# A change to a kernel

A Trainium2 kernel in raw Bass. Each change is traced through the code before it is run; then its result is given, and at the end why.

## The inputs

From the reference program:

~~~python
D_MODEL = 1024
BATCH = 1
SEQ = 256
DEPTH = 1
GRID_W = 64
CTX_LEN = 256
D_MIX = D_MODEL
RET_DIM = 64
RET_WIDTH = D_MIX // 2
RET_HEADS = RET_WIDTH // RET_DIM
RWKV_DIM = 64
RWKV_WIDTH = D_MIX - RET_WIDTH
RWKV_HEADS = RWKV_WIDTH // RWKV_DIM
DECAY_LORA = 64
ICLR_LORA = 64
GATE_LORA = 128
CHUNK = 128
CONV_W = 3
N_EXPERTS = 16
EC_CAPACITY = 2
D_EXPERT = D_MODEL
ROPE_BASE = 10000.0
NORM_EPS = 1e-6
RWKV_GN_EPS = 64e-5
RET_COLS = 5 * RET_WIDTH
RWKV_SPLITS = (RWKV_WIDTH, RWKV_WIDTH, RWKV_WIDTH, DECAY_LORA, DECAY_LORA, ICLR_LORA, GATE_LORA, GATE_LORA)
RWKV_COLS = sum(RWKV_SPLITS)
D_IN = RET_COLS + RWKV_COLS
DEPTH_2 = 2
HEAD_DIM = 64
N_MIXERS = 4
GROUP_WIDTH = D_MODEL // N_MIXERS
N_HEADS = GROUP_WIDTH // HEAD_DIM
ROPE_THETA = 10000.0
EPS = 1e-6
Q_BLOCK = 128
NEG_INF = -1e30
NSA_CMP_LEN = 32
NSA_CMP_STRIDE = 16
NSA_SLC_LEN = 64
NSA_TOP_N = 16
NSA_WINDOW = 512
NSA_FORCED_LOCAL = 2
DIFF_HALF = HEAD_DIM // 2
MLSTM_CHUNK = 64
MLSTM_CONV = 4
def setup_inputs(seed=0):
    out = dict(first_inputs(seed))
    for name, value in second_inputs(seed + 1).items():
        if name != "x":
            out[name + "_2"] = value
    return out
def setup_inputs(seed=0):
    import zlib
    import numpy as np
    out = dict(_drawn_inputs(seed))
    spreads = {}
    factors = {'rwkv_lnx_b': 5.495,
     'diff_norm_2': 5.199,
     'mlstm_conv_b_2': 4.265,
     'mlstm_norm_2': 7.881,
     'norm_ffn_2': 3.16,
     'nsa_cmp_pos_2': 3.262}
    for name, (base, spread) in spreads.items():
        noise = np.random.default_rng([zlib.crc32(name.encode()), seed]).standard_normal(out[name].shape)
        drawn = base * np.exp(spread * noise) if base else spread * noise
        out[name] = jnp.asarray(drawn.astype(out[name].dtype))
    for name, factor in factors.items():
        out[name] = (out[name] * factor).astype(out[name].dtype)
    return out
~~~

## The kernel

This version passes the check below. Parts that the changes do not touch are left out, as marked.

~~~python
from contextlib import ExitStack
import numpy as np
import concourse.bass as bass
from concourse import mybir
ALU = mybir.AluOpType
ACT = mybir.ActivationFunctionType
AX = mybir.AxisListType.X
F32 = mybir.dt.float32
P = 128
D = 1024
T = 256
KT = D // P
# ... lines 13 to 17 left out
H = 8
HD = 64
C = 64
# ... lines 21 to 42 left out
        self.t = nc.alloc_sbuf_tensor("arena", [P, words], F32)
# ... lines 44 to 57 left out
    def temp(self, *shape):
        self.high -= int(np.prod(shape))
        assert self.low <= self.high, (self.low, self.high)
        return self.view(self.high, shape)
class WeightStream:
    def __init__(self, nc, arrays):
        self.arrays = arrays
        self.ring = nc.alloc_sbuf_tensor("weight_ring", [P, NB, SLOT], F32)
        self.landed = [nc.alloc_semaphore(f"weights_landed_{i}") for i in range(NB + NX)]
# ... lines 67 to 85 left out
        self.before = [max((m for m in range(n) if place[m] == place[n]), default=-1) for n in range(len(STREAM))]
# ... lines 87 to 107 left out
    def link(instruction):
        instruction.then_inc(sem, 1)
        count[0] += 1
        engine.wait_ge(sem, count[0])
    return link
def partial_modulation(nc, K, bank, cond, w, bias, used):
    for k in range(4):
        if k == 0:
            nc.tensor.matmul(bank[0:32], K.ones[0:1, 0:32], bias, start=True, stop=False, tile_position=(0, 0),
                             skip_group_check=True)
        nc.tensor.matmul(bank[32 * k:32 * k + 32], cond[:, k, :], w[:, k, :], start=(k > 0), stop=False,
                         tile_position=(0, 32 * k), skip_group_check=True)
    for k in range(4, KT):
        s = k - 4
        last = nc.tensor.matmul(bank[32 * s:32 * s + 32], cond[:, k, :], w[:, k, :], start=False, stop=True,
                                tile_position=(0, 32 * s), skip_group_check=True)
# ... lines 124 to 126 left out
def modulate_and_norm(nc, K):
    A, W = K.A, K.W
# ... lines 129 to 141 left out
    root = A.temp(4)
    with nc.cleanup_on_exit():
# ... lines 144 to 160 left out
        with nc.Block() as block:
            @block.sync
            def _(sp):
# ... lines 164 to 166 left out
                sp.dma_start(K.ident, K.dram["ident"]).then_inc(in_small, 16)
# ... lines 168 to 172 left out
            def _(pool):
                nc.gpsimd.memset(K.ones, 1.0).then_inc(ones_set, 1)
                pool.wait_ge(ones_set, 1)
                nc.gpsimd.memset(K.head_ones, 0.0).then_inc(ones_set, 1)
                pool.wait_ge(ones_set, 2)
                for i in range(2):
                    nc.gpsimd.memset(K.head_ones[i * HD:(i + 1) * HD, i * HD:(i + 1) * HD], 1.0).then_inc(ones_set, 1)
            @block.scalar
            def _(act):
# ... lines 182 to 193 left out
                nc.scalar.activation(root, ms, ACT.Sqrt).then_inc(root_ready, 1)
# ... lines 195 to 202 left out
            def _(dve):
                link = chain(dve, dve_step)
                dve.wait_ge(silu_done, 1)
                for s in range(2):
                    ins = nc.vector.tensor_copy(cond[:, :, 16 * s:16 * s + 16],
                                                cT[:, KT * s:KT * s + KT].unsqueeze(2).broadcast_to([P, KT, 16]))
                    ins.then_inc(cond_ready, 1)
                nc.vector.tensor_reduce(K.sel, K.ident.rearrange("p (k i c) -> p i c k", i=2, c=16)[:, :, 0, :], AX,
# ... lines 211 to 214 left out
                link(nc.vector.reciprocal(rstd, root))
# ... lines 216 to 231 left out
            def _(pe):
# ... lines 233 to 235 left out
                def combine(c):
                    pe.wait_ge(part_kept, c + 1)
                    for s in range(2):
                        nc.tensor.matmul(K.ps[:, 2 * c + s, :], K.sel[:, s:s + 1].broadcast_to([P, P]), part[:, c % 2, :],
# ... lines 240 to 250 left out
                for j in range(4):
# ... lines 252 to 254 left out
                    for q in range(2):
# ... lines 256 to 258 left out
                        for k in range(4):
                            last = nc.tensor.transpose(K.ps[:, n % 4, P * k:P * k + P],
                                                       h[:, j, P * (4 * q + k):P * (4 * q + k + 1)], K.ident)
                        last.then_inc(hT_made, 1)
    A.high = top
def project_in(nc, K):
    A, W = K.A, K.W
    K.qT = A.keep(4, T)
    K.kT = A.keep(4, T)
    K.v_tok = A.keep(TT, 512)
    K.kc_tok = A.keep(TT, 512)
    K.vc_tok = A.keep(TT, 512)
    K.gateT = A.keep(4, 2, T)
# ... lines 272 to 282 left out
    for b in range(4):
        jobs.append((3, "T", b, K.gateT[:, b, 0, :], "silu"))
    for b in range(4):
        jobs.append((4, "T", b, K.gateT[:, b, 1, :], "silu"))
# ... lines 287 to 356 left out
                    nc.vector.scalar_tensor_tensor(o[:, :, 0:T - 1], u[:, :, 1:T], w[:, 2:3], o[:, :, 0:T - 1],
                                                   ALU.mult, ALU.add).then_inc(dve_took, 1)
    A.high += KT * 2 * T
def retention(nc, K):
    A = K.A
    top = A.high
    cos, sin, swap = A.temp(T), A.temp(T), A.temp(P)
    decay_f, decay_b = A.temp(H, T), A.temp(H, T)
    q_decay = A.temp(2, 4, T)
    k_decay = A.temp(2, TT, H)
    q_dec = q_decay
# ... lines 368 to 380 stand in the diff
        with nc.Block() as block:
            @block.sync
            def _(sp):
                for dst, name in ((cos, "rope_cos"), (sin, "rope_sin"), (swap, "swap64")):
                    sp.dma_start(dst, K.dram[name]).then_inc(in_rope, 16)
                for dst, name in ((decay_f, "ret_decay_f"), (decay_b, "ret_decay_b"), (q_decay, "ret_q_decay"),
                                  (k_decay, "ret_k_decay")):
                    sp.dma_start(dst, K.dram[name]).then_inc(in_tables, 16)
            @block.gpsimd
            def _(pool):
                nc.gpsimd.memset(eps, EPS).then_inc(eps_set, 1)
            @block.tensor
            def _(pe):
# ... lines 394 to 400 left out
                        for t in range(TT):
                            last = nc.tensor.matmul(K.ps[:, 4 + d, P * b:P * b + P], k_dec[:, d, t, P * b:P * b + P],
                                                    K.vc_tok[:, t, P * b:P * b + P], start=(t == 0), stop=(t == TT - 1))
                    last.then_inc(state_made, 1)
                pe.wait_ge(rotated, 4)
                def scores(b):
                    if b >= 2:
                        pe.wait_ge(masked, 2 * (b - 1))
                    for i in range(2):
                        rows = slice(HD * i, HD * i + HD)
                        for t in range(TT):
                            last = nc.tensor.matmul(K.ps[:, 2 * (b % 2) + i, T * t:T * t + T],
# ... lines 413 to 418 stand in the diff
                    if b < 3:
                        scores(b + 1)
                    if b >= 2:
                        pe.wait_ge(y_used, b - 1)
                    pe.wait_ge(masked, 2 * b + 2)
                    for d in range(2):
                        y = K.ps[:, 4 + b % 2, T * d:T * d + T]
                        nc.tensor.matmul(y, state[:, d, b, :], q_dec[:, d, b, :], start=True, stop=False,
                                         skip_group_check=True)
                        for i in range(2):
                            for t, t0, t1, at in parts[d]:
                                last = nc.tensor.matmul(y[HD * i:HD * i + HD, t0:t1],
                                                        K.v_tok[:, t, P * b + HD * i:P * b + HD * i + HD],
# ... lines 432 to 440 stand in the diff
                for b in range(4):
                    act.wait_ge(y_made, b + 1)
# ... lines 443 to 450 stand in the diff
                link = chain(dve, dve_step)
                dve.wait_ge(in_tables, 64)
                for d in range(2):
                    for t in range(TT):
                        last = nc.vector.tensor_tensor(
                            k_dec[:, d, t, :].rearrange("p (h e) -> p h e", e=HD),
                            K.kc_tok[:, t, :].rearrange("p (h e) -> p h e", e=HD),
                            k_decay[:, d, t, :].unsqueeze(2).broadcast_to([P, H, HD]), ALU.mult)
                        if t == 1:
                            last.then_inc(k_decayed, 1)
                for n in range(4):
# ... lines 462 to 464 left out
                    link(nc.vector.tensor_tensor(turned[:, n % 2, :].rearrange("p (b t) -> p b t", b=2),
                                                 K.ps[:, n, :].rearrange("p (b t) -> p b t", b=2),
                                                 sin.unsqueeze(1).broadcast_to(wide), ALU.mult))
                    link(nc.vector.tensor_tensor(x, x, cos.unsqueeze(1).broadcast_to(wide), ALU.mult))
# ... lines 469 to 471 left out
                for d in range(2):
                    link(nc.vector.tensor_tensor(q_dec[:, d], K.qT, q_decay[:, d], ALU.mult))
                    dve.wait_ge(state_made, d + 1)
                    nc.vector.tensor_tensor(state[:, d], K.ps[:, 4 + d, :].rearrange("p (b v) -> p b v", v=P),
                                            K.head_ones.unsqueeze(1).broadcast_to([P, 4, P]),
                                            ALU.mult).then_inc(state_kept, 1)
                def mask(b):
                    for i in range(2):
                        h = 2 * b + i
                        dve.wait_ge(scored, h + 1)
                        if b >= 2:
                            dve.wait_ge(y_made, b - 1)
                        s = K.ps[:, 2 * (b % 2) + i, :]
                        p = probs[:, b % 2, i]
                        nc.vector.tensor_tensor(p[:, 0, 0:T], s[:, 0:T], decay_f[:, h, :], ALU.mult)
                        nc.vector.tensor_tensor(p[:, 0, T:3 * P], s[:, T + P:2 * T], decay_f[:, h, 0:P], ALU.mult)
# ... lines 488 to 501 stand in the diff
    A.high = top
    A.low = K.after_mixT
def rwkv_constants(nc, K):
    A = K.A
    K.rwkv_low = A.low
    K.w0, K.w2, K.a2 = A.keep(H), A.keep(512), A.keep(512)
    K.g2 = A.keep(2, 512)
    K.vecs = A.keep(3, 4)
    K.dup_vecs = A.keep(3, H)
    K.masks = A.keep(8, C)
    K.reset = A.keep(2, T)
    K.stateT = A.keep(H, HD)
    K.fold = A.keep(HD)
    K.gn_eps = A.keep(1)
    with nc.cleanup_on_exit():
        landed, cleared, folded = K.sem("landed"), K.sem("cleared"), K.sem("folded")
        with nc.Block() as block:
# ... lines 519 to 533 left out
            def _(dve):
                nc.vector.tensor_tensor(K.fold, K.ident[:, 0:HD], K.ident[:, HD:P], ALU.add).then_inc(folded, 1)
def rwkv_prepare_stage(nc, K, s):
    A = K.A
    lat = s == LAT
    K.dup_low = A.low
    K.da, K.db, K.dk, K.dv = (A.keep(H, T) for _ in range(4))
    K.dr = A.keep(H, T) if lat else None
    K.tot = A.keep(4, H)
# ... lines 543 to 550 left out
    spread = lambda i: K.vecs[:, i, :].unsqueeze(2).broadcast_to([P, 4, T])
    pair = lambda x, p: x[:, 2 * p:2 * p + 2, :]
    RATE = float(np.exp(-0.5))
    with nc.cleanup_on_exit():
# ... lines 555 to 563 left out
        with nc.Block() as block:
# ... lines 565 to 583 left out
            def _(pe):
# ... lines 585 to 598 left out
                for i in range(2):
                    last = nc.tensor.matmul(K.ps[:, 2 + i, :], K.head_ones, t[:, 2 * i:2 * i + 2, :],
# ... lines 601 to 603 left out
            def _(act):
                nc.scalar.activation(wl, wl, ACT.Tanh).then_inc(tanhed, 1)
                act.wait_ge(al_made, 1)
                for b in range(4):
                    nc.scalar.activation(iclr[:, b, :], K.ps[:, b // 2, T * (b % 2):T * (b % 2) + T], ACT.Sigmoid,
                                         bias=K.vecs[:, 0, b:b + 1]).then_inc(iclr_ready, 1)
                for h in range(H):
                    act.wait_ge(z_made, h // 2 + 1)
                    nc.scalar.activation(sg[:, h, :], K.ps[:, 4 + h // 2, T * (h % 2):T * (h % 2) + T], ACT.Sigmoid,
                                         bias=K.w0[:, h:h + 1]).then_inc(sg_ready, 1)
# ... lines 614 to 616 left out
                for i in range(2):
                    nc.scalar.activation(t[:, 2 * i:2 * i + 2, :], K.ps[:, 2 + i, :].rearrange("p (b t) -> p b t", t=T),
                                         ACT.Sqrt).then_inc(root_ready, 1)
# ... lines 620 to 630 left out
            def _(dve):
                link = chain(dve, dve_step)
                link(nc.vector.tensor_tensor(kk, k, spread(1), ALU.mult))
# ... lines 634 to 636 left out
                link(nc.vector.reciprocal(t, t))
# ... lines 638 to 642 left out
                link(nc.vector.scalar_tensor_tensor(iclr, iclr, -1.0, spread(2), ALU.add, ALU.mult))
# ... lines 644 to 651 left out
                def sums(p):
# ... lines 653 to 666 left out
                    for j in range(2):
                        link(nc.vector.tensor_tensor(e[hi, j].rearrange("p (c t) -> p c t", t=C),
                                                     by_chunk[hi, j, :, C - 1:C].broadcast_to([HD, 4, C]),
# ... lines 670 to 681 left out
    A.high = top
def rwkv_chunks_stage(nc, K, s):
    A = K.A
    lat = s == LAT
    if lat:
        K.y = A.temp(H, T)
# ... lines 688 to 706 left out
    before = [max((m for m in range(n) if banks[m] == banks[n]), default=-1) for n in range(len(jobs))]
# ... lines 708 to 712 left out
    mask = lambda i, rows: K.masks[rows, i, :].unsqueeze(1).broadcast_to([rows.stop - rows.start, H, C])
# ... lines 714 to 717 left out
    with nc.cleanup_on_exit():
# ... lines 719 to 725 left out
        with nc.Block() as block:
            @block.tensor
            def _(pe):
# ... lines 729 to 731 left out
                def each(bank, *terms, group=range(H)):
                    for h in group:
                        for d in range(2):
                            rows = half[d]
                            for n, (lhs, rhs) in enumerate(terms):
                                last = nc.tensor.matmul(K.ps[rows, bank, HD * h:HD * h + HD], lhs(rows, d, h), rhs(rows, d, h),
                                                        start=n == 0, stop=n == len(terms) - 1, skip_group_check=True)
# ... lines 739 to 743 left out
                square = lambda t: lambda rows, d, h: t[rows, HD * h:HD * h + HD]
                inverse = lambda rows, d, h: tt_wide[rows, h, HD * d:HD * d + HD]
                state = lambda rows, d, h: K.stateT[rows, h, :]
                def prepare(i, name):
# ... lines 748 to 753 left out
                    if name in ("tv", "tb", "tk"):
                        src = {"tv": K.dv, "tb": K.db, "tk": K.dk}[name]
                        last = each(bank, (channels(src, i), lambda rows, d, h: K.ident[rows, rows]))
                    elif name[0] == "w":
                        await_taken(i, f"p{m - 1}{g}" if m else "lt")
                        for h in group:
                            last = nc.tensor.transpose(K.ps[:, bank, P * (h % 4):P * (h % 4) + P], tt_wide[:, h, :], K.ident)
                    elif name[0] == "u":
                        pe.wait_ge(lm_ready, LEVELS * i + m + 1)
                        last = each(bank, (square(lm[:, m % 2]), inverse), group=group)
                    elif name[0] == "p":
                        await_taken(i, f"w{m}{g}")
                        await_taken(i, f"u{m}{g}")
                        last = each(bank, (square(t_sb), square(u)), group=group)
# ... lines 768 to 773 left out
                for what, i, name in order:
# ... lines 775 to 777 left out
                    elif what == "x":
# ... lines 779 to 782 left out
                        each(5, (channels(K.da, i), state), (square(lak[:, par]), square(vt[:, par]))).then_inc(x_made, 1)
                    elif what == "sa":
                        pe.wait_ge(x_taken, i + 1)
                        await_taken(i, f"p{LEVELS - 1}1")
                        each(5, (square(tt[:, par]), square(x))).then_inc(sa_made, 1)
                    else:
                        pe.wait_ge(sa_taken, i + 1)
                        await_taken(i, "tk")
                        each(7, (square(bt[:, par]), square(sa)), (square(kt[:, par]), square(vt[:, par]))).then_inc(s_made, 1)
                        if lat:
# ... lines 793 to 795 left out
                            each(6, (state, channels(K.dr, i)), (square(sa), square(arb[:, par])),
                                 (square(vt[:, par]), square(ark[:, par]))).then_inc(y_made, 1)
# ... lines 798 to 829 left out
            def _(pool):
                nc.gpsimd.memset(tt_wide, 0.0).then_inc(cleared, 1)
                for i in range(NS):
                    pool.wait_ge(took["dve"], ordinal[NP * i + index["l"]])
                    for m in range(LEVELS):
                        if m >= 2:
                            pool.wait_ge(made, made_at(i, f"u{m - 2}1"))
                        nc.gpsimd.tensor_tensor(heads(lm[:, m % 2]), heads(l_sb), mask(m, whole), ALU.mult).then_inc(lm_ready, 1)
            @block.vector
            def _(dve):
                link = chain(dve, dve_step)
                dve.wait_ge(cleared, 1)
                for what, i, name in order:
                    if what == "prepare":
# ... lines 844 to 857 left out
                        elif name == "lt":
                            link(nc.vector.tensor_tensor(heads(t), heads(src), mask(5, whole), ALU.mult))
                            for d in range(2):
                                done = nc.vector.tensor_tensor(diagonal(d), heads(t[half[d]]),
                                                               K.fold[half[d]].unsqueeze(1).broadcast_to([HD, H, C]), ALU.add)
                        elif name == "lak":
                            done = nc.vector.tensor_tensor(heads(lak[:, i % 2]), heads(src), mask(6, whole), ALU.mult)
                        elif name in ("arb", "ark"):
                            dst = (arb if name == "arb" else ark)[:, i % 2]
                            done = nc.vector.tensor_tensor(heads(dst), heads(src), mask(7, whole), ALU.mult)
# ... lines 868 to 876 left out
                    elif what == "state":
# ... lines 878 to 880 left out
                        nc.vector.tensor_tensor(st, st, K.tot[:, i, :].unsqueeze(2).broadcast_to([P, H, HD]),
                                                ALU.mult).then_inc(s_taken, 1)
    A.high = top
    if not lat:
        A.low = K.dup_low
# ... lines 886 to 890 left out
    K.A.high = K.A.t.shape[1]
    rwkv_chunks_stage(nc, K, LAT)
def rwkv_output(nc, K):
    A = K.A
    y = K.y
    g, bonus = K.da, K.db
    sq, root = A.keep(H, T), A.keep(H, T)
    per_head = lambda i: K.dup_vecs[:, i, :].unsqueeze(2).broadcast_to([P, H, T])
    part = lambda ap, n: ap[:, 2 * n:2 * n + 2, :]
    bank = lambda n: K.ps[:, n, :].rearrange("p (h t) -> p h t", t=T)
    with nc.cleanup_on_exit():
        mean_made, centred, squared, var_made, rooted, z_ready, folded, dve_step = (K.sem("o_" + n) for n in (
            "mean_made", "centred", "squared", "var_made", "rooted", "z_ready", "folded", "dve_step"))
        g_made, g_taken = K.sem("o_g_made"), K.sem("o_g_taken")
        prod_ready, bonus_made = K.sem("o_prod_ready"), K.sem("o_bonus_made")
        with nc.Block() as block:
            @block.tensor
            def _(pe):
                for n in range(4):
                    nc.tensor.matmul(bank(n), K.head_ones, part(y, n), start=True, stop=True).then_inc(mean_made, 1)
                for n in range(4):
                    pe.wait_ge(squared, n + 1)
                    nc.tensor.matmul(bank(4 + n), K.head_ones, part(sq, n), start=True, stop=True).then_inc(var_made, 1)
# ... lines 914 to 922 left out
                pe.wait_ge(rooted, 4)
                for n in range(4):
                    pe.wait_ge(prod_ready, n + 1)
                    nc.tensor.matmul(bank(4 + n), K.head_ones, part(bonus, n), start=True, stop=True).then_inc(bonus_made, 1)
# ... lines 927 to 934 left out
            def _(act):
# ... lines 936 to 938 left out
                for n in range(4):
                    act.wait_ge(var_made, n + 1)
                    nc.scalar.activation(part(root, n), bank(4 + n), ACT.Sqrt, bias=K.gn_eps[:, 0:1],
                                         scale=1.0 / HD).then_inc(rooted, 1)
# ... lines 943 to 945 left out
                for n in range(4):
                    act.wait_ge(folded, n + 1)
                    nc.scalar.activation(K.mixT[:, 4 + n, :], K.ps[:, n, 0:T], ACT.Copy)
            @block.vector
            def _(dve):
# ... lines 951 to 964 left out
                for n in range(4):
                    dve.wait_ge(rooted, n + 1)
                    link(nc.vector.reciprocal(part(root, n), part(root, n)))
                    link(nc.vector.tensor_tensor(part(y, n), part(y, n), part(root, n), ALU.mult))
# ... lines 969 to 971 left out
    A.low = K.rwkv_low
    A.high = A.t.shape[1]
def mixers_out(nc, K):
    A, W = K.A, K.W
    K.x = A.keep(TT, D)
    K.gt2 = A.keep(D)
    K.base = A.low
    K.h2 = A.keep(TT, D)
# ... lines 980 to 987 left out
    sums, ms, root = A.temp(6), A.temp(4), A.temp(4)
    with nc.cleanup_on_exit():
# ... lines 990 to 992 left out
        ms_ready, rooted, x_ready, squared = K.sem("ms_ready"), K.sem("rooted"), K.sem("x_ready"), K.sem("squared")
        mod_bank = [0, 1, 6, 7, 0, 1, 2, 3]
        with nc.Block() as block:
# ... lines 996 to 1004 left out
            def _(pe):
# ... lines 1006 to 1014 left out
                def combine(m):
                    pe.wait_ge(part_kept, m + 1)
                    nc.tensor.matmul(K.ps[:, mod_bank[m], :], K.sel[:, 1:2].broadcast_to([P, P]), part[:, m % 2, :],
                                     start=True, stop=True).then_inc(mod_made, 1)
                partial(0, None)
                for m in range(1, 8):
# ... lines 1021 to 1024 left out
                    for n in range(2):
                        w = W.take(pe)
                        for t in range(TT):
                            for k in range(KT):
                                last = nc.tensor.matmul(K.ps[:, 2 + 2 * n + t, :], K.mixT[:, k, P * t:P * t + P],
# ... lines 1030 to 1037 left out
            def _(act):
# ... lines 1039 to 1058 left out
                nc.scalar.activation(root[:, 0:2], ms[:, 0:2], ACT.Sqrt).then_inc(rooted, 1)
# ... lines 1060 to 1064 left out
                nc.scalar.activation(root[:, 2:4], ms[:, 2:4], ACT.Sqrt).then_inc(rooted, 1)
            @block.vector
            def _(dve):
                link = chain(dve, dve_step)
                dve.wait_ge(silued, 1)
                nc.vector.tensor_copy(cond, cT[:, KT:2 * KT].unsqueeze(2).broadcast_to([P, KT, 32])).then_inc(cond_ready, 1)
# ... lines 1071 to 1089 left out
                dve.wait_ge(rooted, 1)
                link(nc.vector.reciprocal(root[:, 0:2], root[:, 0:2]))
                for t in range(TT):
                    link(nc.vector.scalar_tensor_tensor(mix[:, t, :], mix[:, t, :], root[:, t:t + 1], gt1,
# ... lines 1094 to 1097 left out
                dve.wait_ge(rooted, 2)
                link(nc.vector.reciprocal(root[:, 2:4], root[:, 2:4]))
                for t in range(TT):
                    link(nc.vector.scalar_tensor_tensor(K.h2[:, t, :], K.x[:, t, :], root[:, 2 + t:3 + t], g2,
                                                        ALU.mult, ALU.mult))
                    link(nc.vector.tensor_tensor(K.h2[:, t, :], K.h2[:, t, :], sh2, ALU.add))
    A.high = top
def route(nc, K):
    A = K.A
    K.xsT = A.keep(KT, NE * CAP)
    K.scatter = A.keep(NE, T)
# ... lines 1109 to 1117 left out
    spread = A.temp(2, 4, P)
# ... lines 1119 to 1121 left out
    rows = nc.dram_tensor("affinity_rows", (NE, T), F32).ap()
    with nc.cleanup_on_exit():
# ... lines 1124 to 1130 left out
        with nc.Block() as block:
# ... lines 1132 to 1140 left out
            def _(pe):
                for n in range(4):
                    t, q = n // 2, n % 2
                    for k in range(4):
                        c = P * (4 * q + k)
                        last = nc.tensor.transpose(K.ps[:, n, P * k:P * k + P], K.h2[:, t, c:c + P], K.ident)
# ... lines 1147 to 1155 left out
                for t in range(TT):
                    last = nc.tensor.transpose(K.ps[0:NE, 5, P * t:P * t + P], aff[:, t, :], K.ident)
# ... lines 1158 to 1166 left out
                for n in range(8):
# ... lines 1168 to 1170 left out
                    for k in range(4):
                        last = nc.tensor.transpose(K.ps[:, 4 + n % 4, P * k:P * k + P], spread[:, n % 2, k, :], K.ident)
                    last.then_inc(wide_made, 1)
            @block.scalar
            def _(act):
# ... lines 1176 to 1181 left out
                for t in range(TT):
                    nc.scalar.activation(aff[:, t, :], K.ps[:, 4, NE * t:NE * t + NE], ACT.Exp, bias=top8[:, t:t + 1],
# ... lines 1184 to 1196 left out
            def _(dve):
# ... lines 1198 to 1202 left out
                link(nc.vector.reciprocal(total, total))
                nc.vector.tensor_tensor(aff, aff, total.unsqueeze(2).broadcast_to([P, TT, NE]),
# ... lines 1205 to 1207 left out
                for t in range(TT):
# ... lines 1209 to 1215 left out
                    nc.vector.tensor_tensor(sel[:, t, :].rearrange("p (e c) -> p e c", c=CAP),
                                            rank[:, t, :].unsqueeze(2).broadcast_to([P, NE, CAP]),
                                            places.unsqueeze(1).broadcast_to([P, NE, CAP]),
                                            ALU.is_equal).then_inc(sel_ready, 1)
                dve.wait_ge(sel_ready, 2)
                for t in range(TT):
                    link(nc.vector.tensor_tensor(weighted[:, t, :].rearrange("p (e c) -> p e c", c=CAP),
                                                 sel[:, t, :].rearrange("p (e c) -> p e c", c=CAP),
                                                 aff[:, t, :].unsqueeze(2).broadcast_to([P, NE, CAP]), ALU.mult))
                for n in range(8):
# ... lines 1226 to 1229 left out
                    nc.vector.tensor_copy(spread[:, n % 2].rearrange("p e (r c) -> p e r c", c=CAP),
                                          w.unsqueeze(2).broadcast_to([P, 4, 4, CAP])).then_inc(wide_ready, 1)
    A.high = top
def experts(nc, K):
    A, W = K.A, K.W
# ... lines 1235 to 1241 left out
    sums, ms, root = A.temp(4), A.temp(2), A.temp(2)
    with nc.cleanup_on_exit():
# ... lines 1244 to 1246 left out
        ms_ready, rooted, dve_step = K.sem("ms_ready"), K.sem("rooted"), K.sem("dve_step")
        strip = lambda j: slice(CAP * j, CAP * j + CAP)
        with nc.Block() as block:
# ... lines 1250 to 1253 left out
            def _(pe):
# ... lines 1255 to 1261 left out
                for e in range(NE):
# ... lines 1263 to 1265 left out
                    for k in range(KT):
                        for j in range(4):
                            last = nc.tensor.matmul(K.ps[strip(j), 4, :], K.xsT[:, k, CAP * e:CAP * e + CAP],
                                                    ws[j][:, k, :], start=(k == 0), stop=(k == KT - 1),
                                                    skip_group_check=True)
# ... lines 1271 to 1276 left out
                    for c in range(4):
                        last = nc.tensor.transpose(K.ps[:, 5, P * c:P * c + P], gu[:, P * c:P * c + P], K.ident)
# ... lines 1279 to 1285 left out
                    for n in range(2):
                        for i in range(2):
                            for j in range(4):
                                k = 2 * j + i
                                last = nc.tensor.matmul(K.ps[strip(j), 6 + n, :], hidT[:, k // 4, k % 4, :],
                                                        wd[n][:, k, :], start=(i == 0), stop=(i == 1),
                                                        skip_group_check=True)
# ... lines 1293 to 1297 left out
            def _(act):
# ... lines 1299 to 1316 left out
                nc.scalar.activation(root, ms, ACT.Sqrt).then_inc(rooted, 1)
            @block.vector
            def _(dve):
# ... lines 1320 to 1333 left out
                dve.wait_ge(rooted, 1)
                link(nc.vector.reciprocal(root, root))
                for t in range(TT):
                    link(nc.vector.scalar_tensor_tensor(y[:, t, :], y[:, t, :], root[:, t:t + 1], K.gt2,
                                                        ALU.mult, ALU.mult))
                    link(nc.vector.tensor_tensor(K.x[:, t, :], K.x[:, t, :], y[:, t, :], ALU.add))
    A.high = top
    A.low = K.base
def attention_inputs(nc, K, layer):
    A, W = K.A, K.W
    A.low = K.base
    K.zT = A.keep(16, T)
    K.ztok = A.keep(TT, 1280)
    K.zhigh = A.high
    top = A.high
    gain, h, hT = A.temp(D), A.temp(TT, D), A.temp(KT, T)
    sums, ms, root = A.temp(2), A.temp(2), A.temp(2)
# ... lines 1351 to 1353 left out
    with nc.cleanup_on_exit():
        landed, squared, ms_ready, rooted, h_ready = (K.sem(n) for n in (
            "gain_landed", "squared", "ms_ready", "rooted", "h_ready"))
        t_made, t_kept, made, act_took, dve_took, dve_step = (K.sem(n) for n in (
            "t_made", "t_kept", "made", "act_took", "dve_took", "dve_step"))
        with nc.Block() as block:
# ... lines 1360 to 1364 left out
            def _(pe):
                for n in range(4):
                    t, q = n // 2, n % 2
                    pe.wait_ge(h_ready, t + 1)
                    for k in range(4):
                        c = P * (4 * q + k)
                        last = nc.tensor.transpose(K.ps[:, n, P * k:P * k + P], h[:, t, c:c + P], K.ident)
# ... lines 1372 to 1391 left out
            def _(act):
# ... lines 1393 to 1395 left out
                nc.scalar.activation(root, ms, ACT.Sqrt).then_inc(rooted, 1)
# ... lines 1397 to 1406 left out
            def _(dve):
# ... lines 1408 to 1410 left out
                dve.wait_ge(rooted, 1)
                link(nc.vector.reciprocal(root, root))
                dve.wait_ge(landed, 16)
                for t in range(TT):
                    nc.vector.scalar_tensor_tensor(h[:, t, :], K.x[:, t, :], root[:, t:t + 1], gain,
# ... lines 1416 to 1420 left out
    A.high = top
def mixer_preparation(nc, K, layer):
    A = K.A
    zT, ztok = K.zT, K.ztok
    K.qrot = A.keep(2, T)
    K.mq = A.keep(2, 2, T)
    K.kcT = A.keep(16)
    K.vc = A.keep(HD)
    K.gates = A.keep(TT, 12)
    K.fsum = A.keep(TT, 4)
    K.igate = A.keep(TT, 4)
    K.nlam = A.keep(1)
    K.sub_g = A.keep(HD)
    K.head_g = A.keep(256)
# ... lines 1435 to 1457 left out
    with nc.cleanup_on_exit():
# ... lines 1459 to 1464 left out
        with nc.Block() as block:
# ... lines 1466 to 1504 left out
            def _(act):
# ... lines 1506 to 1521 left out
                nc.scalar.activation(fa, fa, ACT.Ln, bias=K.ones[:, 0:1]).then_inc(f_ln, 1)
            @block.vector
            def _(dve):
                link = chain(dve, dve_step)
                def rotate(n):
# ... lines 1527 to 1530 left out
                    link(nc.vector.tensor_tensor(t, K.ps[:, n % 4, :].rearrange("p (b t) -> p b t", b=2),
                                                 sin.unsqueeze(1).broadcast_to(wide), ALU.mult))
                    link(nc.vector.tensor_tensor(dst, src, cos.unsqueeze(1).broadcast_to(wide), ALU.mult))
                    nc.vector.tensor_tensor(dst, dst, t, ALU.add).then_inc(rotated, 1)
                dve.wait_ge(params_in, 16 * len(params))
                for i in range(2):
                    for half in range(2):
                        view = zT[:, 2 + i, 16 * half:16 * half + 240].rearrange("p (n l) -> p l n", l=16)
                        last = nc.vector.tensor_tensor(blocks[:, i, 16 * half:16 * half + 16, :], view,
                                                       pos[:, i, 16 * half:16 * half + 16].unsqueeze(2)
                                                       .broadcast_to([P, 16, 15]), ALU.add)
# ... lines 1542 to 1555 left out
                per_tile = lambda at: gate_b[:, at:at + 4].unsqueeze(1).broadcast_to([P, TT, 4])
# ... lines 1557 to 1575 left out
    A.high = top
def attention(nc, K, layer):
    A = K.A
    zT, ztok = K.zT, K.ztok
    K.o = A.keep(TT, D)
    K.den = A.keep(TT, 4)
    K.em = A.keep(TT, 4)
    top = A.high
    bias = A.temp(2, TT, T)
# ... lines 1585 to 1598 left out
    with nc.cleanup_on_exit():
# ... lines 1600 to 1603 left out
        with nc.Block() as block:
            @block.sync
            def _(sp):
                for dst, name in ((bias, "attn_bias"), (cmp_bias, "cmp_bias"), (cmp_on, "cmp_on")):
                    sp.dma_start(dst, K.dram[name]).then_inc(masks_in, 16)
            @block.tensor
            def _(pe):
                def score(u):
# ... lines 1612 to 1636 left out
                    if kind == "mlstm":
                        for h in range(4):
                            for k in range(t + 1):
                                at = T * (h // 2) + P * k
                                last = nc.tensor.matmul(K.ps[:, 2 + h % 2, at:at + P],
                                                        K.igate[:, k, h:h + 1].broadcast_to([P, P]), K.ident,
                                                        start=True, stop=True)
                    last.then_inc(scored, 1)
                def turn(u):
# ... lines 1646 to 1649 left out
                    for j in range(4):
                        if kind == "cmp":
                            last = nc.tensor.transpose(K.ps[0:16, 4, P * j:P * j + P], scores[:, u % 2, j, 0:16], K.ident)
                        else:
                            for k in range(t + 1):
                                n = (t + 1) * j + k
                                last = nc.tensor.transpose(K.ps[:, 4 + n // 4, P * (n % 4):P * (n % 4) + P],
                                                           scores[:, u % 2, j, P * k:P * k + P], K.ident)
# ... lines 1658 to 1689 left out
            def _(act):
                def exps(u):
# ... lines 1692 to 1694 left out
                    for j in range(heads_of[kind]):
                        s = scores[:, u % 2, j, 0:n]
                        if kind in ("cmp", "mlstm"):
                            last = nc.scalar.activation(s, s, ACT.Exp, bias=nmax[:, u % 2, j:j + 1])
                        else:
                            last = nc.scalar.activation(s, s, ACT.Exp, bias=nmax[:, u % 2, j:j + 1],
# ... lines 1701 to 1723 left out
            def _(dve):
                link = chain(dve, dve_step)
                def maxima(u):
# ... lines 1727 to 1732 left out
                    if kind == "mlstm":
                        src = K.ps[:, 2:4, :].rearrange("p a (b t) -> p (a b) t", t=T)
                        link(nc.vector.scalar_tensor_tensor(s, src[:, :, 0:n], 1.0, bias[:, 0, t, 0:n].unsqueeze(1)
                                                            .broadcast_to([P, 4, n]), ALU.mult, ALU.add))
# ... lines 1737 to 1749 left out
                    else:
                        src, m = src[:, :, 0:n], bias[:, 1 if kind == "dil" else 0, t, 0:n]
                    nc.vector.scalar_tensor_tensor(s, src, scale[kind], m.unsqueeze(1).broadcast_to([P, nh, n]),
# ... lines 1753 to 1755 left out
                def weigh(u):
# ... lines 1757 to 1760 left out
                    if kind == "cmp":
                        link(nc.vector.tensor_tensor(s[:, 0:4, 0:16], s[:, 0:4, 0:16], cmp_on[:, t, :].unsqueeze(1)
                                                     .broadcast_to([P, 4, 16]), ALU.mult))
# ... lines 1764 to 1767 left out
                        link(nc.vector.reciprocal(z[:, u % 2, 0:4], z[:, u % 2, 0:4]))
                        link(nc.vector.tensor_copy(coef[:, u % 2, :].rearrange("p (b a) -> p a b", a=2),
                                                   z[:, u % 2, 0:4].rearrange("p (a b) -> p a b", a=2)))
                    elif kind == "diff":
                        zz = z[:, u % 2]
                        link(nc.vector.reciprocal(zz, zz))
# ... lines 1774 to 1795 left out
                    else:
                        link(nc.vector.reciprocal(z[:, u % 2, 0:4], z[:, u % 2, 0:4]))
# ... lines 1798 to 1800 left out
                def output(u):
# ... lines 1802 to 1812 left out
                    by = c.unsqueeze(2).broadcast_to([P, 4, HD])
# ... lines 1814 to 1830 left out
    A.high = top
def attention_out(nc, K, layer):
    A, W = K.A, K.W
    top = A.high
    sq, den = A.temp(TT, 512), A.temp(TT, 4)
    ss, root = A.temp(TT, 8), A.temp(TT, 8)
    lam_init = 0.8 - 0.6 * float(np.exp(-0.3 * layer))
    ztok, o = K.ztok, K.o
    with nc.cleanup_on_exit():
        ms_ready, rooted, o_ready, t_made, t_kept, made, dve_step = (K.sem(n) for n in (
            "ms_ready", "rooted", "o_ready", "t_made", "t_kept", "made", "dve_step"))
        with nc.Block() as block:
# ... lines 1843 to 1846 left out
            def _(pe):
                pe.wait_ge(o_ready, 1)
                for n in range(4):
                    t, q = n // 2, n % 2
                    for k in range(4):
                        c = P * (4 * q + k)
                        last = nc.tensor.transpose(K.ps[:, n, P * k:P * k + P], o[:, t, c:c + P], K.ident)
                    last.then_inc(t_made, 1)
                pe.wait_ge(t_kept, 4)
                for n in range(2):
                    w = W.take(pe)
                    for t in range(TT):
                        for k in range(KT):
                            last = nc.tensor.matmul(K.ps[:, 4 + 2 * t + n, :], K.mixT[:, k, P * t:P * t + P], w[:, k, :],
# ... lines 1861 to 1867 left out
            def _(act):
                act.wait_ge(ms_ready, 1)
                nc.scalar.activation(root, ss, ACT.Sqrt).then_inc(rooted, 1)
                for n in range(4):
                    t, q = n // 2, n % 2
                    act.wait_ge(t_made, n + 1)
                    nc.scalar.activation(K.mixT[:, 4 * q:4 * q + 4, P * t:P * t + P],
                                         K.ps[:, n, :].rearrange("p (k t) -> p k t", t=P), ACT.Copy).then_inc(t_kept, 1)
            @block.vector
            def _(dve):
# ... lines 1878 to 1882 left out
                link(nc.vector.reciprocal(den, den))
                for t in range(TT):
                    h = heads(o[:, t, 512:768])
                    link(nc.vector.tensor_tensor(h, h, den[:, t, :].unsqueeze(2).broadcast_to([P, 4, HD]), ALU.mult))
# ... lines 1887 to 1890 left out
                dve.wait_ge(rooted, 1)
                link(nc.vector.reciprocal(root, root))
                link(nc.vector.tensor_scalar(root[:, :, 0:4], root[:, :, 0:4], 1.0 - lam_init, None, ALU.mult))
                link(nc.vector.tensor_tensor(ztok[:, :, 768:1024], ztok[:, :, 768:1024],
                                             K.head_g.unsqueeze(1).broadcast_to([P, TT, 256]), ALU.mult))
# ... lines 1896 to 1909 left out
    A.high = top
def feed_forward(nc, K, layer):
    A, W = K.A, K.W
    A.low = K.base
# ... lines 1914 to 1918 left out
    sums, ms, root = A.temp(4), A.temp(4), A.temp(4)
    final_gain = A.temp(D)
    with nc.cleanup_on_exit():
        landed, squared, ms_ready, rooted, h_ready = (K.sem(n) for n in (
# ... lines 1923 to 1926 left out
        with nc.Block() as block:
# ... lines 1928 to 1975 left out
            def _(act):
# ... lines 1977 to 1979 left out
                nc.scalar.activation(root[:, 0:2], ms[:, 0:2], ACT.Sqrt).then_inc(rooted, 1)
# ... lines 1981 to 1990 left out
                if last_layer:
# ... lines 1992 to 1995 left out
                    nc.scalar.activation(root[:, 2:4], ms[:, 2:4], ACT.Sqrt).then_inc(rooted, 1)
            @block.vector
            def _(dve):
# ... lines 1999 to 2001 left out
                dve.wait_ge(rooted, 1)
# ... lines 2003 to 2017 left out
                if last_layer:
                    dve.wait_ge(squared, 4)
                    nc.vector.tensor_scalar(ms[:, 2:4], sums[:, 2:4], 1.0 / D, EPS, ALU.mult, ALU.add).then_inc(ms_ready, 1)
                    dve.wait_ge(rooted, 2)
# ... lines 2022 to 2025 left out
    A.high = top
# ... lines 2027 to 2030 left out
    K = Kept()
    K.nc, K.dram, K.out = nc, dram, out
    K.A = Arena(nc, 127 * 256)
    K.W = WeightStream(nc, dram)
    K.out_stored = nc.alloc_semaphore("out_stored")
    K.ps = nc.alloc_psum_tensor("psum", [P, 8, 512], F32)
    A = K.A
    K.ident = A.keep(P)
    K.ones = A.keep(P)
    K.head_ones = A.keep(P)
    K.sel = A.keep(2)
    K.mixT = A.keep(KT, T)
    K.glT = A.keep(2, T)
    K.after_mixT = A.low
    K.rT = A.temp(4, T)
    K.rkT = A.temp(4, 2 * T)
    K.rvT = A.temp(4, 2 * T)
    K.wlT = A.temp(2 * T)
    K.alT = A.temp(2 * T)
    K.hT = A.temp(KT, 2 * T)
    for n, stage in enumerate(STAGES):
        K.stage = n + 1
# ... lines 2053 to 2058 left out
    def sem(self, name):
        return self.nc.alloc_semaphore(f"stage{self.stage}_{name}")
# ... lines 2061 to 2191 left out
~~~

## The check

Each version is built for the chip and then run in the instruction-level simulator with its race detector on. The run must end, and the outputs must be finite and agree with the reference within bounds. A version can fail by a data race, a semaphore race, a deadlock, NaN or inf, wrong values, a read of memory that it has not written, or a refusal by the build. The simulator fills memory that was never written with NaN and refuses most reads of bytes that still belong to an earlier tile. The race detector takes semaphore waits and drains, with what follows from them, as order. Queue order serves between TensorE's matmuls and transposes, except in the row-tile case below; on another engine it does not order a compute instruction's write after an earlier compute instruction's read, whatever the distance. It also counts as data races, when nothing orders them, two engines on one PSUM bank and 32-partition quadrant, reads included; two matmuls from different row tiles of one tiling mode into one bank and quadrant; and two Pool instructions in which different Q7 cores both read or both write the same 16 partitions, the cores being counted from each operand's start partition. A wait on an engine's compute instruction covers its earlier compute instructions. Most reads of SBUF or PSUM bytes last written under another tensor's name are refused, padding included.

## Change 1, to the kernel above

~~~diff
--- before.py
+++ after.py
@@ -368,13 +368,14 @@
     state = A.temp(2, 4, P)
     k_dec, turned = A.temp(2, TT, 512), A.temp(2, 512)
     probs = A.view(A.high, (2, 2, 2, 3 * P))
-    square, root = A.temp(2, 512), A.temp(2, 512)
+    square, root, inverse = A.temp(2, 512), A.temp(2, 8), A.temp(2, 8)
     eps = A.temp(1)
     parts = {0: ((0, 0, T, 0), (1, P, T, T)), 1: ((0, 0, P, 0), (1, 0, T, P))}
     with nc.cleanup_on_exit():
         in_rope, in_tables = K.sem("rope_landed"), K.sem("tables_landed")
         swapped, rotated = K.sem("swapped"), K.sem("rotated")
         eps_set, dve_step = K.sem("eps_set"), K.sem("dve_step")
+        inverted, spread_made = K.sem("inverted"), K.sem("spread_made")
         k_decayed, state_made, state_kept = K.sem("k_decayed"), K.sem("state_made"), K.sem("state_kept")
         scored, masked = K.sem("scored"), K.sem("masked")
         y_made, squared, summed, rooted, y_used = (K.sem(n) for n in ("y_made", "squared", "summed", "rooted", "y_used"))
@@ -413,6 +414,14 @@
                                                     K.kT[rows, b, P * t:P * t + P], K.qT[rows, b, :],
                                                     start=True, stop=True)
                         last.then_inc(scored, 1)
+                def spread(b):
+                    pe.wait_ge(inverted, b + 1)
+                    for n in range(4):
+                        for i in range(2):
+                            last = nc.tensor.matmul(K.ps[HD * i:HD * i + HD, 6 + b % 2, P * n:P * n + P],
+                                                    inverse[:, b % 2, 2 * n + i:2 * n + i + 1].broadcast_to([P, HD]), K.ident,
+                                                    start=True, stop=True, skip_group_check=True)
+                    last.then_inc(spread_made, 1)
                 scores(0)
                 pe.wait_ge(state_kept, 2)
                 for b in range(4):
@@ -432,9 +441,14 @@
                                                         probs[:, b % 2, i, d, at:at + t1 - t0],
                                                         start=False, stop=(t == 1), skip_group_check=True)
                     last.then_inc(y_made, 1)
+                    if b:
+                        spread(b - 1)
                     pe.wait_ge(squared, b + 1)
-                    nc.tensor.matmul(K.ps[:, 6 + b % 2, :], K.head_ones, square[:, b % 2, :],
-                                     start=True, stop=True).then_inc(summed, 1)
+                    for n in range(4):
+                        last = nc.tensor.matmul(K.ps[:, 6 + b % 2, 2 * n:2 * n + 2], square[:, b % 2, P * n:P * n + P],
+                                                K.head_ones[:, ::HD], start=True, stop=True, skip_group_check=True)
+                    last.then_inc(summed, 1)
+                spread(3)
             @block.scalar
             def _(act):
                 act.wait_ge(eps_set, 1)
@@ -443,8 +457,8 @@
                     nc.scalar.activation(square[:, b % 2, :], K.ps[:, 4 + b % 2, :], ACT.Square).then_inc(squared, 1)
                     act.wait_ge(summed, b + 1)
                     if b >= 2:
-                        act.wait_ge(y_used, b - 1)
-                    nc.scalar.activation(root[:, b % 2, :], K.ps[:, 6 + b % 2, :], ACT.Sqrt, bias=eps[:, 0:1],
+                        act.wait_ge(inverted, b - 1)
+                    nc.scalar.activation(root[:, b % 2, :], K.ps[:, 6 + b % 2, 0:8], ACT.Sqrt, bias=eps[:, 0:1],
                                          scale=1.0 / HD).then_inc(rooted, 1)
             @block.vector
             def _(dve):
@@ -488,14 +502,21 @@
                         nc.vector.tensor_tensor(p[:, 1, 0:P], s[:, 0:P], decay_b[:, h, P:T], ALU.mult)
                         nc.vector.tensor_tensor(p[:, 1, P:3 * P], s[:, T:2 * T], decay_b[:, h, :],
                                                 ALU.mult).then_inc(masked, 1)
+                def invert(b):
+                    dve.wait_ge(rooted, b + 1)
+                    if b >= 2:
+                        dve.wait_ge(spread_made, b - 1)
+                    nc.vector.reciprocal(inverse[:, b % 2, :], root[:, b % 2, :]).then_inc(inverted, 1)
                 mask(0)
+                mask(1)
                 for b in range(4):
-                    if b < 3:
-                        mask(b + 1)
-                    dve.wait_ge(rooted, b + 1)
+                    invert(b)
+                    if b < 2:
+                        mask(b + 2)
+                    dve.wait_ge(spread_made, b + 1)
                     n = square[:, b % 2, :]
-                    link(nc.vector.reciprocal(root[:, b % 2, :], root[:, b % 2, :]))
-                    nc.vector.tensor_tensor(n, K.ps[:, 4 + b % 2, :], root[:, b % 2, :], ALU.mult).then_inc(y_used, 1)
+                    link(nc.vector.tensor_copy(n, K.ps[:, 6 + b % 2, :]))
+                    nc.vector.tensor_tensor(n, K.ps[:, 4 + b % 2, :], n, ALU.mult).then_inc(y_used, 1)
                     dve.wait_ge(y_used, b + 1)
                     link(nc.vector.tensor_tensor(n, n, K.gateT[:, b].rearrange("p d t -> p (d t)"), ALU.mult))
                     link(nc.vector.tensor_tensor(K.mixT[:, b, :], n[:, 0:T], n[:, T:2 * T], ALU.add))
~~~

### Trace

1. The diff, hunk by hunk.
- Allocation: `square` stays (2, 512), `root` shrinks to (2, 8), `inverse` (2, 8) is new. Semaphores `inverted` and `spread_made` are new.
- PE: new `spread(b)` writes bank 6 + b%2, all 512 columns. The head sum becomes four matmuls into columns 0:8 of the same bank. `spread(b - 1)` follows `y_made`, and `spread(3)` ends the stream.
- ACT: the root reads columns 0:8 and waits on `inverted, b - 1` instead of `y_used, b - 1`.
- DVE: new `invert(b)`. `mask(1)` moves ahead of the loop and `mask(b + 2)` follows `invert(b)`. A copy of the spread bank into `square` replaces the reciprocal as the step before the normalising product.

2. Space and aliasing. `square, root` took 2048 words. The new trio takes 1024 + 16 + 16 = 1056, so the arena need falls. `probs` is viewed at `A.high` before `square` is taken: 2·2·2·384 = 3072 words, exactly `k_dec` (2048) plus `turned` (1024). It does not touch `square`, `root` or `inverse`. `mask(1)` now stands ahead of the loop, and both masks still follow `dve.wait_ge(state_made, d + 1)` for d = 1, so PE has finished with `k_dec`.

3. Operands and arithmetic. The sum matmul has stationary `square[:, b % 2, P * n:P * n + P]`, 128 by 128, and moving `K.head_ones[:, ::HD]`, columns 0 and 64. Output column 2n + i holds, per partition, the sum over head i of one time step in chunk n. In `spread`, out[m, c] = Σp inverse[p, 2n+i]·ident[p, c] = inverse[c, 2n+i], written to rows 64i..64i+63 and columns 128n..128n+127. That is the right factor for each head and time step. Stationary width is 64 and all 128 rows are used, so there is one row tile and two column tiles. Every matmul is a complete one with `start=True`. The Trainium skill's PSUM page says `first_mm` clears bits and not data, so disjoint columns keep their values. Output of 512 fp32 fits one bank. A stationary broadcast of a column is already used with `K.sel`. Values close.

4. Banks 6 and 7: can two engines meet there?
- b = 0: PE sums to bank 6, `summed` = 1. ACT reads 0:8, `rooted` = 1. DVE inverts, `inverted` = 1. PE spreads to bank 6 after `pe.wait_ge(inverted, b + 1)`. DVE copies after `dve.wait_ge(spread_made, b + 1)`.
- b = 2: the sum overwrites bank 6. PE has passed `pe.wait_ge(y_used, b - 1)`, that is `y_used` ≥ 1, and the copy of b = 0 precedes that product through `link`. Bank 7 with b = 1 and 3 behaves alike. No conflict.

5. `root` and `inverse` reuse. ACT's root(2) overwrites half 0 after `inverted` ≥ 1, whose increment sits on the reciprocal that read it. `invert(2)` overwrites `inverse` half 0 after `spread_made` ≥ 1, whose increment is on the last matmul reading it. Both are ordered.

6. Does the order deadlock? DVE: mask(0) and mask(1) need `scored` 4, given by `scores(0)` and by `scores(1)` in PE's b = 0. PE's b = 0 needs `masked` 2, then `squared` 1, and ACT supplies it. `invert(0)` needs `rooted` 1. `mask(2)` needs `scored` 6 and `y_made` 1. PE gives `scores(2)` at the start of b = 1, before `spread(0)`. PE's b = 2 issues `scores(3)` on `masked` ≥ 4, then needs `y_used` ≥ 1 and `masked` ≥ 6, both reachable. `spread(1)` needs `inverted` 2 and DVE reaches it. `mask(3)` needs `scored` 8, already issued before `spread(1)`. b = 3 needs `y_used` 2 and `masked` 8, and the final `spread(3)` needs `inverted` 4. Everything proceeds.

7. `probs` and banks 0..3. `mask(2)` overwrites `probs` half 0 after `y_made` ≥ 1, and `mask(3)` overwrites half 1 after `y_made` ≥ 2. `scores(2)` overwrites banks 0 and 1 after `masked` ≥ 2, and `scores(3)` banks 2 and 3 after `masked` ≥ 4. Ordered.

8. `square`, first uses. ACT writes half 0 for b = 0 and PE reads it for the sum. DVE's copy writes it after `spread_made` 1, which lies later on PE than the sum, so PE's reads are covered.

9. `square`, reuse. ACT for b = 2 runs `nc.scalar.activation(square[:, b % 2, :], ...)` into half 0, guarded only by `act.wait_ge(y_made, b + 1)`, `y_made` ≥ 3. For b = 0, DVE still touches half 0 after its `y_used` increment: `n = n * gateT` reads and writes it, then the add into `K.mixT[:, 0, :]` reads both halves of `n`. Does `y_made` 3 imply those finished?
- Before `y_made` 3, PE waited for `y_used` ≥ 1. That increment is on the product, ahead of the gate and the add.
- PE also waited for `masked` ≥ 6, made by `mask(2)`. In the old order `mask(2)` sat in DVE's iteration b = 1, after both `link` waits of iteration 0, and so closed this reuse.
- In the new order `mask(2)` runs in iteration 0 after `invert(0)` and before the copy, so `masked` = 6 says nothing about the gate or the add.
- `scores(3)` waits on `masked` ≥ 4, older still. `spread(0)` waited on `inverted` 1, older too. `inverted` 2 would cover iteration 0, but `spread(1)`, which waits for it, comes after the `y_made` 3 increment.
- ACT's own earlier waits are `summed` 2 and `y_made` 2. `act.wait_ge(inverted, b - 1)` asks only for 1, and comes after the square write.
No path remains from the gate and add of b = 0 to ACT's square of b = 2.

10. The last trip repeats it: ACT's square(3) writes half 1 on `y_made` 4, which rests on `y_used` 2 and `masked` 8. `mask(3)` now precedes the copy of b = 1, so the gate and add of b = 1 are unordered against it as well.

11. In time, PE must run the y matmuls after `y_used` 1 while DVE runs two vector operations, so values may survive. The detector judges order by semaphores, and the conflicting accesses occur on every schedule. Steps 3 to 7 leave no build refusal, deadlock or unwritten read ahead of it. The forecast is a data race on `square` half 0 between ACT's Square for b = 2 and DVE's gate product and add for b = 0, exposed by moving `mask(2)` ahead of them.

Verdict before the run: it fails with a data race (chance of passing: 4 in 100).

### Result

The version failed with a data race.

~~~text
RaceCondition: Single-core race (core 0)
WRITE(arena) without proper synchronization with prior op READ(arena) which is DVE instruction #118, but this WRITE is only synchronized with DVE instructions through #116.
Prior Instruction I-1094 : DVE TensorTensor wait:S[stage3_dve_step]>=12 out=[dt.float32@arena_set+386:[[32512, 128], [1, 256]]] in=[dt.float32@arena_set+14432:[[32512, 128], [1, 256]], dt.float32@arena_set+14688:[[32512, 128], [1, 256]]] op=AluOpType.add  update:S[stage3_dve_step]++1
Current Instruction I-1004 : ACT Activation wait:S[stage3_y_made]>=3 out=[dt.float32@arena_set+14432:[[32512, 128], [1, 512]]] in=[dt.float32@psum_set+2048:[[4096, 128], [1, 512]], 0, 1, 0] func=ActivationFunctionType.Square  update:S[stage3_squared]++1
~~~

## Trying a fix

Step 9 found this, and step 10 its repeat. The late ACT write is I-1004 (`y_made` >= 3, offset 14432, `square` half 0); the prior DVE read is I-1094, #118, the add into `K.mixT[:, 0, :]`, while ACT's order reaches only #116. ACT needs DVE's iteration b - 2 finished, which `inverted` >= b shows.

~~~diff
--- before.py
+++ after.py
@@ -455,8 +455,8 @@
                 for b in range(4):
                     act.wait_ge(y_made, b + 1)
+                    if b >= 2:
+                        act.wait_ge(inverted, b)
                     nc.scalar.activation(square[:, b % 2, :], K.ps[:, 4 + b % 2, :], ACT.Square).then_inc(squared, 1)
                     act.wait_ge(summed, b + 1)
-                    if b >= 2:
-                        act.wait_ge(inverted, b - 1)
                     nc.scalar.activation(root[:, b % 2, :], K.ps[:, 6 + b % 2, 0:8], ACT.Sqrt, bias=eps[:, 0:1],
                                          scale=1.0 / HD).then_inc(rooted, 1)
~~~

`inverted` reaches b at `invert(b - 1)`, which DVE issues after the `link` waits on the gate product and add of b - 2. The stronger wait also covers the reuse of `root`. The risk is a deadlock, but `invert(1)` needs `rooted` 2 and `invert(2)` needs `rooted` 3, both from earlier ACT trips, and PE's `spread(1)` needs no `squared` 3. A fault hidden behind this one remains a small chance. Chance of passing: 92 in 100.

The patched version passed the check.

The pass confirms that `inverted` >= b before the Square ends the reported race without a deadlock; the patched version was not run on a chip. It is a real cure and keeps the whole change. Its price is that the Square also waits for `invert(b - 1)`, whose reciprocal it does not need. A semaphore of its own on the add into `K.mixT` would order only what is needed. The b = 3 pair was not tested alone.

## Why change 1 failed

The rule is the check's: waits order a write after another engine's read. The Trainium skill's architecture overview agrees that engines run independently and meet only at semaphores, so a chip is exposed; whether values are corrupted on one was not tested. Before the change, `mask(b + 1)` ran `mask(2)` behind iteration 0's `link` waits, and so its `masked` increments covered the last readers of `square`.

The trace in hindsight. The forecast was right. Step 9 decided it, by listing what `y_made` 3 implies, and it also named `inverted` 2 as a value that would cover iteration 0, which is what the patch waits for. Recounted: 1024 + 16 + 16 = 1056 words; `mask(2)` ends at `masked` 6; `scores(3)` waits for 4. The failing run does not separately report the gate product of step 9 or the b = 3 pair of step 10; both follow from the code. The patched version covers step 10's pair with `inverted` >= 3, and its pass shows that the check finds no further fault once that wait is in place. Step 11's remark on timing was not tested. No deciding line was left out.

To carry over. When a block of work is moved earlier on one engine, list every reuse of a buffer that its semaphore increment used to cover, and check that each reuse still waits for an increment ordered after the buffer's last read or write, not merely for the one that frees the PSUM bank.
